# A change to a kernel

A Trainium2 kernel in raw Bass. Each change is traced through the code before it is run; then its result is given, and at the end why.

## The inputs

From the reference program:

~~~python
D_MODEL = 1024
BATCH = 1
SEQ = 512
DEPTH = 2
DEC_BATCH = 8
DEC_SEQ = 8
PAST_LEN = 4096
PAGE_SIZE = 128
POOL_WINDOWS = (2, 4, 8, 16)
POOL_GROUPS = 4
POOL_GW = D_MODEL // 16
POOL_W = POOL_GROUPS * POOL_GW
POOL_KEEP = max(POOL_WINDOWS) - 1
MLA_HEADS = 8
QK_NOPE = D_MODEL // 16
QK_ROPE = D_MODEL // 32
V_HEAD = D_MODEL // 16
Q_LORA = 3 * D_MODEL // 8
KV_LORA = D_MODEL // 4
ROPE_THETA = 10000.0
MLA_SCALE = (QK_NOPE + QK_ROPE) ** -0.5
Q_BLOCK = 128
GM_CHUNK = 128
GM_GROUPS = 4
GM_GC = D_MODEL // 16
GM_W = GM_GROUPS * GM_GC
D_FF = ((8 * D_MODEL // 3 + 255) // 256) * 256
CONV_W = 3
N_GATES = 3
IN_SIZES = (POOL_W, Q_LORA, KV_LORA, QK_ROPE, GM_W, GM_W, N_GATES * D_MODEL)
IN_COLS = sum(IN_SIZES)
IN_SPLITS = tuple(int(v) for v in np.cumsum(IN_SIZES)[:-1])
ALPHA = (2.0 * DEPTH) ** 0.25
BETA = (8.0 * DEPTH) ** -0.25
RMS_EPS = 1e-6
LN_EPS = 1e-5
kernel_name = "hybrid_pool_mla_gmlp_deepnorm_step"
~~~

The reference program's inputs, by name, type and shape:

~~~text
x_prompt: float32 [1, 512, 1024]
x_sample: float32 [8, 8, 1024]
cache_ckv: float32 [2, 320, 128, 256]
cache_kpe: float32 [2, 320, 128, 32]
state_pool: float32 [2, 8, 15, 256]
state_ffn: float32 [2, 8, 2, 5632]
page_table: int32 [8, 32]
w_in: float32 [2, 1024, 4512]
pool_w: float32 [2, 4, 64, 64]
pool_scale: float32 [2, 256]
w_pool_out: float32 [2, 256, 1024]
q_norm_g: float32 [2, 384]
w_uq: float32 [2, 384, 768]
kv_norm_g: float32 [2, 256]
w_uk: float32 [2, 256, 8, 64]
w_uv: float32 [2, 256, 8, 64]
w_mla_out: float32 [2, 512, 1024]
v_norm_g: float32 [2, 256]
v_norm_b: float32 [2, 256]
w_spatial: float32 [2, 4, 128, 128]
b_spatial: float32 [2, 4, 128]
w_gmlp_out: float32 [2, 256, 1024]
w_out: float32 [2, 1024, 1024]
ln1_g: float32 [2, 1024]
ln1_b: float32 [2, 1024]
w_up: float32 [2, 1024, 5632]
conv_w: float32 [2, 3, 5632]
conv_b: float32 [2, 5632]
w_down: float32 [2, 2816, 1024]
ln2_g: float32 [2, 1024]
ln2_b: float32 [2, 1024]
~~~

## The kernel

This version passes the check below. Parts that the changes do not touch are left out, as marked.

~~~python
from contextlib import ExitStack
import concourse.bass as bass
from concourse import mybir
F32 = mybir.dt.float32
F32R = mybir.dt.float32r
I32 = mybir.dt.int32
ALU = mybir.AluOpType
ACT = mybir.ActivationFunctionType
AX = mybir.AxisListType
P = 128
D = 1024
DT = D // P
SEQ = 512
DB, DS = 8, 8
NS = DB * DS
T = SEQ + NS
HT = T // 2
DEPTH = 2
PAGES = 32
WINDOWS = (2, 4, 8, 16)
KEEP = max(WINDOWS) - 1
HEADS, NOPE, ROPE, VH = 8, 64, 32, 64
QL, KL = 384, 256
QT, KT = QL // P, KL // P
FF = 2816
FT = FF // P
FH = FT // 2
SCALE = float((NOPE + ROPE) ** -0.5)
ALPHA = float((2.0 * DEPTH) ** 0.25)
RMS_EPS, LN_EPS = 1e-6, 1e-5
NEG = -1.0e30
KR0 = 256 + QL + KL
UV0 = KR0 + ROPE
GATE0 = UV0 + 512
EXTP = KEEP + SEQ
EXTS = KEEP + DS
EXT = EXTP + DB * EXTS
CVP, CVS = 2 + SEQ, 2 + DS
CV = CVP + DB * CVS
# ... lines 40 to 46 stand in the diff
UW = FH * P
WSTEP = 128
M_IN, M_UQ, M_MIX, M_OUT, M_FFN = 0, 6, 10, 34, 38
M_HALF = FH + DT // 2
NM = M_FFN + 2 * M_HALF
C_PS, C_QG, C_KG, C_VG, C_VB, C_1G, C_1B, C_2G, C_2B = 0, 2, 5, 7, 9, 11, 19, 27, 35
C_CW, C_CB = 43, 43 + 3 * 2 * FT
NPAR = C_CB + 2 * FT
N_STORES = 15
N_MEET = 6
CONST_COLS = [("ident", 128), ("rot", 128), ("cos", T), ("sin", T), ("triu", 128), ("cmask", 128),
# ... lines 58 to 69 stand in the diff
        top = [0]
        def region(nbytes):
            base = top[0]
            top[0] += (nbytes + 31) // 32 * 32
            return base
        r_x = region(DT * TB)
        r_xs = region(2 * DT * TB)
        r_m = region(2 * FH * TB)
        r_y = region(4 * TB)
        r_z = region(11 * TB)
        r_q = region(18432)
# ... lines 81 to 87 stand in the diff
            return nc.alloc_sbuf_tensor_at("m_" + name, shape, dt, offset=base + offset, align_bytes=4)
        X = at("X", [P, DT, T], F32, r_x)
        XH = at("XH", [P, DT, T], F32R, r_xs)
        XL = at("XL", [P, DT, T], F32R, r_xs + DT * TB)
        LSQ = at("LSQ", [P, DT, T], F32, r_xs + DT * TB)
        Z = at("Z", [P, 10, T], F32, r_z)
        XIO = at("XIO", [P, 5, D], F32, r_z)
        SQ = at("SQ", [P, 7, T], F32, r_xs)
        T1 = at("T1", [P, 2, EXT], F32, r_xs + 7 * TB)
        T2 = at("T2", [P, 2, EXT], F32, r_xs + 7 * TB + 2 * EXT * 4)
        DD = at("DD", [P, 2, T], F32, r_xs + 7 * TB + 4 * EXT * 4)
        PTO = at("PTO", [P, 2, 256], F32, r_xs + 9 * TB + 4 * EXT * 4)
        CQH = at("CQH", [P, QT, T], F32R, r_xs)
        CQL = at("CQL", [P, QT, T], F32R, r_xs + 3 * TB)
        QR = at("QR", [64, 4, T], F32, r_xs + 6 * TB)
        ROT = at("ROT", [P, T], F32, r_xs + 10 * TB)
        WUKN = at("WUKN", [P, KT, 512], F32, r_xs + 11 * TB)
        WKZH = at("WKZH", [P, 2, KL], F32R, r_xs + 30784)
        WKZL = at("WKZL", [P, 2, KL], F32R, r_xs + 32832)
# ... lines 107 to 109 left out
        CKH = at("CKH", [P, KT, T], F32R, r_m + 12 * TB)
        CKL = at("CKL", [P, KT, T], F32R, r_m + 14 * TB)
        KPF = at("KPF", [64, T], F32, r_m + 16 * TB)
        OAC = at("OAC", [P, DB, KL], F32, r_m + 17 * TB)
        CKS = at("CKS", [P, KT, NS], F32, r_m + 17 * TB + 8192)
        VN = at("VN", [NS, KL], F32, r_m + 17 * TB + 8704)
        o = r_m
        EX = at("EX", [P, 2, EXT], F32, o); o += 2 * EXT * 4
        RS = at("RS", [P, 3, T], F32, o); o += 3 * TB
# ... lines 119 to 123 left out
        STN = at("STN", [DB * KEEP, 256], F32, o); o += 1024
        BSP = at("BSP", [P, 2, P], F32, o); o += 1024
        PWB = at("PWB", [P, 2, P], F32, o); o += 1024
        assert o <= r_m + 12 * TB
# ... lines 128 to 144 stand in the diff
        NMX = at("NMX", [P, DB, 5], F32, o); o += DB * 5 * 4
        SU = at("SU", [P, DB, 4], F32, o); o += DB * 16
        AL = at("AL", [P, DB, 4], F32, o); o += DB * 16
        LR = at("LR", [P, DB], F32, o); o += DB * 4
# ... lines 149 to 154 left out
        o = r_xs
# ... lines 156 to 158 left out
        WUKH = at("WUKH", [P, KT, 512], F32R, o); o += 4096
        WUKL = at("WUKL", [P, KT, 512], F32R, o); o += 4096
        assert o <= r_xs + 2 * DT * TB
        KNH = at("KNH", [P, 4, SEQ], F32R, r_z)
# ... lines 163 to 167 left out
        MAX = at("MAX", [P, 2, 16, 2], F32, r_t + 4096)
        SUM = at("SUM", [P, 2, 16, 2], F32, r_t + 4096 + 256)
# ... lines 170 to 178 left out
        RN = at("RN", [P, T], F32, r_q + TB)
        FTS = at("FTS", [18, 2 * FH, P], F32, r_q + 2 * TB)
        SF = at("SF", [16, 2 * FF], F32, r_z)
        SFT = at("SFT", [P, 2 * FT, 16], F32, r_z + 22528)
        o = r_z
# ... lines 184 to 187 left out
        HX = at("HX", [P, T], F32, o); o += TB
        assert o <= r_z + 22528
        HH = at("HH", [P, FH, T], F32R, r_m)
        HL = at("HL", [P, FH, T], F32R, r_m + FH * TB)
        WS = at("WS", [P, 2, UW], F32, r_w)
        WH = at("WH", [P, 2, UW], F32R, r_w + 2 * UW * 4)
        WL = at("WL", [P, 2, UW], F32R, r_w + 4 * UW * 4)
        CST = at("CST", [P, CONST_W], F32, r_c)
# ... lines 196 to 205 stand in the diff
            col += n
        IDR = at("IDR", [P, P], F32R, r_q + 16384)
        CM3 = at("CM3", [P, 384], F32R, r_q + 16896)
        PS = ctx.enter_context(nc.psum_tensor("PS", [P, 8, 512], F32))
        CREDIT = {
            "w_lo": 2, "mm_done0": 1, "mm_done1": 1, "mm_free0": 1, "mm_free1": 1,
            "n_lo": DT, "pv_mm": RAWS, "o_acc": 1,
# ... lines 213 to 216 left out
        S = {}
        for names in (
                "w_landed0 w_landed1 w_hi w_lo",
                "mm_done0 mm_done1 mm_free0 mm_free1",
                "met_pe met_act met_dve past",
                "consts params par_mm table idx_ready x_in x_mm x_ready x_hi x_lo y_mm y_tok y_stored "
                "stored",
                "n_xs n_sum n_xc n_sq n_ss n_var n_std n_xn n_x n_hi n_lo",
                "pw_zero br_in qkv_sq v_sum v_centred v_sq ss br_var br_std v_scaled v_norm v_turned vt",
                "st_mm st_ev ws_mm wx8 bd_mm bdw dd ya_mm ya tl pool_tail pto sp_mm",
# ... lines 227 to 233 stand in the diff
                "a_s_mm a_max a_exp a_turned a_pt0 a_pt1 a_pv a_yb yt_mm yb_hi yb_lo",
                "xr_hi xr_lo y_hi y_lo m_sum m_hi m_lo",
                "sf_in sf_turned sft e_prefix0 e_prefix1 e_free0 e_free1 c_ready silu h_ready h_hi h_lo "
                "ft_mm ft_ev",
        ):
# ... lines 239 to 242 left out
        def landings(l, slot, u):
            return l * len(range(slot, NU2, RAWS)) + len(range(slot, u, RAWS))
        def meet(e, mine, l, k):
            e.drain().then_inc(S[mine], 1)
            for other in ("met_pe", "met_act", "met_dve"):
                e.wait_ge(S[other], l * N_MEET + k + 1)
# ... lines 249 to 253 left out
        def pair(par, rows=slice(0, P)):
            return PS[rows, 2 * par:2 * par + 2, 0:HT]
        def packed(par):
# ... lines 257 to 263 left out
        def _(sp):
# ... lines 265 to 272 left out
            sp.dma_start(CST[:, :], consts).then_inc(S["consts"], 16)
            sp.dma_start(XIO[:, 0:4, :], x_prompt.rearrange("o (k p) d -> p (o k) d", p=P))\
                .then_inc(S["x_in"], 16)
            sp.dma_start(XIO[0:NS, 4, :], x_sample.rearrange("b t d -> (b t) d"))\
                .then_inc(S["x_in"], 16)
            for l in range(DEPTH):
# ... lines 279 to 289 left out
            sp.wait_ge(S["y_stored"], 32)
        @block.gpsimd
        def _(pool):
            for name, n in CREDIT.items():
# ... lines 294 to 321 stand in the diff
        @block.scalar
        def _(act):
            def copy(out, in_):
                return nc.scalar.activation(out, in_, ACT.Copy)
# ... lines 326 to 329 left out
            act.dma_start(PTB[:, :], page_table.rearrange("b n -> (b n)").partition_broadcast(P))\
                .then_inc(S["table"], 16)
            for ll in range(DEPTH):
                row = 0
                for w in (pool_scale, q_norm_g, kv_norm_g, v_norm_g, v_norm_b, ln1_g, ln1_b, ln2_g, ln2_b):
                    n = w.shape[1] // P
                    act.dma_start(NPT[row:row + n, ll, 0, :], w[ll].rearrange("(n p) -> n p", p=P))\
                        .then_inc(S["params"], 16)
                    row += n
                taps = conv_w[ll].rearrange("k (n p) -> (k n) p", p=P)
                act.dma_start(NPT[:, ll, 1, :], taps[0:P]).then_inc(S["params"], 16)
                act.dma_start(NPT[0:4, ll, 2, :], taps[P:P + 4]).then_inc(S["params"], 16)
# ... lines 342 to 349 left out
            def norm(n, g0, b0):
# ... lines 351 to 355 left out
                for k in range(DT):
                    act.wait_ge(S["n_xn"], n * DT + k + 1)
                    nc.scalar.activation(X[:, k, :], X[:, k, :], ACT.Identity, bias=PAR[:, b0 + k:b0 + k + 1],
                                         scale=PAR[:, g0 + k:g0 + k + 1]).then_inc(S["n_x"], 1)
                    act.wait_ge(S["n_x"], n * DT + k + 1)
                    copy(XH[:, k, :], X[:, k, :]).then_inc(S["n_hi"], 1)
            for l in range(DEPTH):
# ... lines 363 to 386 left out
                for i in range(2):
                    ins = nc.scalar.activation(Z[:, 8 + i, :], Z[:, 8 + i, :], ACT.Identity,
                                               bias=PAR[:, C_VB + i:C_VB + i + 1],
                                               scale=PAR[:, C_VG + i:C_VG + i + 1])
                ins.then_inc(S["v_norm"], 1)
# ... lines 392 to 399 left out
                for i in range(2):
                    ins = nc.scalar.activation(h2(YA[:, i, :]), pair(i), ACT.Copy,
                                               scale=PAR[:, C_PS + i:C_PS + i + 1])
                ins.then_inc(S["ya"], 1)
# ... lines 404 to 418 left out
                act.wait_ge(S["kpe"], l + 1)
# ... lines 420 to 428 left out
                for h in range(2):
                    ins = copy(WUKT[:, 2 * h:2 * h + 2, :], PS[:, h, :].rearrange("p (n c) -> p n c", n=2))
                ins.then_inc(S["wukt"], 1)
# ... lines 432 to 436 left out
                copy(KTO[0:NS, 4, :], PS[0:NS, 7, 4 * ROPE:5 * ROPE]).then_inc(S["cto"], 1)
# ... lines 438 to 441 left out
                for dst, src in ((o_ckv_s, CTO), (o_kpe_s, KTO)):
                    act.dma_start(dst[bass.ds(l, 1)].rearrange("o b t c -> (o b t) c"), src[0:NS, 4, :])\
                        .then_inc(S["stored"], 16)
                copy(VN[:, :], CTO[0:NS, 4, :])
                act.wait_ge(S["wukt"], l + 1)
                act.wait_ge(S["wk_zero"], l + 1)
                with act.Fori(0, 4) as i:
                    act.wait_ge(S["qs_mm"], CREDIT["qs_mm"] + l * 4 + i)
                    for e in range(2):
                        half = slice(64 * e, 64 * e + 64)
                        ins = copy(WKZH[half, e, :],
                                   WUKT[half, bass.ds(i, 1), :].rearrange("p o c -> p (o c)"))
                    ins.then_inc(S["ws_hi"], 1)
                act.wait_ge(S["stored"], (l * N_STORES + 7) * 16)
                past(act)
                meet(act, "met_act", l, 2)
                act.dma_start(WUK2[:, :, :], w_uk[bass.ds(l, 1)].rearrange("o (k p) h n -> p (o k) (h n)", p=P))\
# ... lines 459 to 465 stand in the diff
                copy(PT[0:NS, :, :], PS[0:NS, 6, :].rearrange("p (t q) -> p t q", t=4)).then_inc(S["in_pt"], 1)
                def keys(u):
                    for half in range(2):
                        act.wait_ge(S["kt_mm"], (l * NU2 + u) * 4 + 2 * half + 1)
                        copy(KT2[:, half, 0, :], PS[:, 2 + 2 * half, :]).then_inc(S["kt_act"], 1)
                def probs(u):
                    act.wait_ge(S["p_turned"], l * NU2 + u + 1)
                    act.wait_ge(S["pv_mm"], CREDIT["pv_mm"] + l * NU2 + u)
                    if u == 0:
                        act.wait_ge(S["in_pv"], l + 1)
                    copy(PT[:, :, :], PS[:, 6, :].rearrange("p (j q) -> p j q", j=4)).then_inc(S["pt_ev"], 1)
# ... lines 477 to 484 stand in the diff
                    keys(u)
                    if u >= 1:
                        probs(u - 1)
                    exponentials(u)
                probs(NU2 - 1)
                act.wait_ge(S["cdf"], l + 1)
                nc.scalar.activation(CEX[:, :, :], CDF[:, :, :], ACT.Exp).then_inc(S["cex"], 1)
# ... lines 492 to 494 left out
                meet(act, "met_act", l, 3)
# ... lines 496 to 499 left out
                copy(IDR[:, :], C["ident"])
                for z in (0, 2):
                    nc.scalar.activation(CM3[:, z * P:(z + 1) * P], C["ident"], ACT.Copy, scale=0.0)
                copy(CM3[:, P:2 * P], C["cmask"]).then_inc(S["pre_hi"], 1)
# ... lines 504 to 511 left out
                def exponentials(u):
                    n = (u % 4 + 1) * P
                    act.wait_ge(S["a_max"], l * 16 + u + 1)
                    for e in range(2):
                        slot = 2 * (u % 2) + e
                        act.wait_ge(S["a_turned"], CREDIT["a_turned"] + l * 32 + 2 * u + e - 3)
                        nc.scalar.activation(PP[:, slot, 0:n], PS[:, slot, 0:n], ACT.Exp,
                                             bias=MAX[:, 1, u, e:e + 1], scale=SCALE,
                                             accum_out=SUM[:, 0, u, e:e + 1]).then_inc(S["a_exp"], 1)
# ... lines 521 to 579 left out
                for hf in range(2):
# ... lines 581 to 583 left out
                    for q, (t0, t1) in enumerate(((0, 8), (8, 16), (16, 22))):
                        act.wait_ge(S["ft_mm"], CREDIT["ft_mm"] + (l * 2 + hf) * 3 + q + 1)
                        bank = 4 + 2 * (q % 2)
                        for h in range(2):
                            a, z = t0 + 4 * h, min(t0 + 4 * h + 4, t1)
                            ins = copy(FTS[:, a:z, :], PS[0:18, bank + h, 0:(z - a) * P]
                                       .rearrange("p (n c) -> p n c", n=z - a))
                        ins.then_inc(S["ft_ev"], 1)
                    act.wait_ge(S["ft_ev"], CREDIT["ft_ev"] + (l * 2 + hf) * 3 + 3)
                    for par in range(2):
                        src = FTS[:, par * FH:(par + 1) * FH, :].rearrange("p n c -> p (n c)")
                        for dst, rows in ((o_ffn_p, slice(0, 2)), (o_ffn_s, slice(2, 18))):
                            act.dma_start(
                                dst[bass.ds(l, 1), :, :, bass.ds(hf * (FH * P) + par * FF, FH * P)]
                                .rearrange("o b k c -> (o b k) c"), src[rows]).then_inc(S["stored"], 16)
# ... lines 599 to 611 left out
        def _(pe):
# ... lines 613 to 630 left out
            def tile_of(l, u, wpar, m, par, kts, xh, xl, w=None, rows=P, parts=None, before=0, at0=0):
# ... lines 632 to 634 left out
                project(par, kts, w, xh, xl, rows, parts, before, at0).then_inc(S[f"mm_done{par}"], 1)
# ... lines 636 to 650 left out
            ident = C["ident"]
            pe.wait_ge(S["consts"], 16)
# ... lines 653 to 667 left out
            for l in range(DEPTH):
# ... lines 669 to 730 left out
                for u in range(2):
# ... lines 732 to 734 left out
                    for j in range(2):
                        tile_of(l, U_UQ + u, u, M_UQ + 2 * u + 1, j, QT, of(CQH), of(CQL),
                                w=lambda part, k: part[:, u, k * 384 + 256 + j * 64:k * 384 + 256 + (j + 1) * 64],
                                rows=64)
# ... lines 739 to 754 left out
                pe.wait_ge(S["kpe"], l + 1)
                for tt in range(5):
                    n = P if tt < 4 else NS
                    bank = 2 + tt // 2 if tt < 4 else 6
                    for ct in range(KT):
                        at0 = (tt % 2) * 256 + ct * P if tt < 4 else ct * P
                        pe.transpose(PS[0:n, bank, at0:at0 + P], Z[:, 3 + ct, tt * P:tt * P + n], ident)
                    mm = pe.transpose(PS[0:n, 7, tt * ROPE:(tt + 1) * ROPE], Z[0:ROPE, 5, tt * P:tt * P + n],
                                      ident[0:ROPE, 0:ROPE])
# ... lines 764 to 766 left out
                with pe.Fori(0, 4) as i:
# ... lines 768 to 770 left out
                    for e in range(2):
                        pe.matmul(PS[:, 5, e * NS:(e + 1) * NS], C["sel"][0:64, e * P:(e + 1) * P],
                                  tile(QPE, i)[:, SEQ:T], start=True, stop=True)
                        for ct in range(KT):
                            c = slice(ct * P, (ct + 1) * P)
                            mm = three(PS[:, 4, (2 * e + ct) * NS:(2 * e + ct + 1) * NS],
                                       WKZH[:, e, c], WKZL[:, e, c], qh, ql, True, True)
# ... lines 778 to 784 stand in the diff
                mm.then_inc(S["in_mm"], 1)
                def turn_keys(u):
                    pe.wait_ge(S[f"g_landed{u % RAWS}"], 32 * landings(l, u % RAWS, u + 1))
                    for half in range(2):
                        for ct in range(KT):
                            for j in range(4):
                                c = j * KL + ct * P
# ... lines 792 to 820 stand in the diff
                    for j in range(4):
                        for half in range(2):
# ... lines 823 to 843 stand in the diff
                values(NU2 - 1)
                pe.wait_ge(S["cmb"], l + 1)
                pe.matmul(PS[:, 0, 0:2 * DB], C["swap"], CMB[:, :, :].rearrange("p a b -> p (a b)"), start=True, stop=True)\
                    .then_inc(S["sw_mm"], 1)
                pe.wait_ge(S["dg"], l + 1)
                for ct in range(KT):
                    for b in range(DB):
                        mm = pe.matmul(PS[:, 4 + ct, b * NS:(b + 1) * NS], OAC[:, b, ct * P:(ct + 1) * P], DG[:, b, :],
                                       start=True, stop=True)
                    mm.then_inc(S["ol_mm"], 1)
                meet(pe, "met_pe", l, 3)
                pe.wait_ge(S["pre_lo"], 2 * l + 1)
                for i in range(4):
                    for ct in range(KT):
                        c = slice(i * P, (i + 1) * P)
                        mm = three(PS[:, i, :], WUKH[:, ct, c], WUKL[:, ct, c],
                                   CKH[:, ct, 0:SEQ], CKL[:, ct, 0:SEQ], ct == 0, ct == KT - 1)
# ... lines 861 to 978 left out
            pe.wait_ge(S["n_lo"], CREDIT["n_lo"] + 2 * DEPTH * DT)
# ... lines 980 to 988 left out
        def _(dve):
# ... lines 990 to 994 left out
            def norm(n):
# ... lines 996 to 999 left out
                for k in range(DT):
                    dve.scalar_tensor_tensor(out=h2(X[:, k, :]), in0=pair(2), scalar=-1.0 / D,
                                             in1=h2(X[:, k, :]), op0=ALU.mult, op1=ALU.add)\
                        .then_inc(S["n_xc"], 1)
                dve.wait_ge(S["n_ss"], n + 1)
                dve.tensor_scalar(h2(RN[:, :]), pair(3), 1.0 / D, LN_EPS, ALU.mult, ALU.add)\
# ... lines 1006 to 1009 left out
                for k in range(DT):
                    dve.tensor_tensor(X[:, k, :], X[:, k, :], RN[:, :], ALU.mult).then_inc(S["n_xn"], 1)
                    if k >= 2:
                        split(k - 2)
                split(DT - 2)
                split(DT - 1)
            dve.wait_ge(S["table"], 16)
# ... lines 1017 to 1033 stand in the diff
                dve.tensor_copy(PARS[:, ll, C_CW:C_CW + P], PS[:, 4 + ll, P:2 * P])
                ins = dve.tensor_copy(PARS[:, ll, C_CW + P:NPAR], PS[:, 4 + ll, 2 * P:2 * P + 48])
            ins.then_inc(S["idx_ready"], 1)
            for k in range(DT):
# ... lines 1038 to 1045 left out
            for l in range(DEPTH):
                dve.tensor_copy(PAR[:, :], PARS[:, bass.ds(l, 1), :].rearrange("p o n -> p (o n)"))
# ... lines 1048 to 1063 left out
                for i in range(2):
                    ins = dve.scalar_tensor_tensor(out=h2(Z[:, 8 + i, :]), in0=pair(2), scalar=-1.0 / 256,
                                                   in1=h2(Z[:, 8 + i, :]), op0=ALU.mult, op1=ALU.add)
                ins.then_inc(S["v_centred"], 1)
                dve.wait_ge(S["ss"], l + 1)
                for k, (bank, n, eps) in enumerate(((0, QL, RMS_EPS), (1, KL, RMS_EPS), (3, 256, LN_EPS))):
                    ins = dve.tensor_scalar(h2(RS[:, k, :]), pair(bank), 1.0 / n, eps, ALU.mult, ALU.add)
                ins.then_inc(S["br_var"], 1)
                dve.wait_ge(S["st_mm"], l + 1)
                for i in range(2):
                    ins = dve.tensor_copy(seqs(EX[:, i, EXTP:EXT], EXTS)[:, :, 0:KEEP],
                                          PS[:, 4, i * P:i * P + 120].rearrange("p (b k) -> p b k", b=DB))
                ins.then_inc(S["st_ev"], 1)
# ... lines 1077 to 1086 left out
                for i in range(2):
                    ins = dve.tensor_tensor(Z[:, 8 + i, :], Z[:, 8 + i, :], RS[:, 2, :], ALU.mult)
                ins.then_inc(S["v_scaled"], 1)
                dve.wait_ge(S["bd_mm"], l + 1)
                dve.tensor_tensor(BDW[:, :, :], PS[0:NS, 4, 0:256].rearrange("p (g c) -> p g c", g=4),
                                  C["bmask"][0:NS, :].rearrange("p (o c) -> p o c", o=1).to_broadcast([NS, 4, NS]),
                                  ALU.mult).then_inc(S["bdw"], 1)
# ... lines 1094 to 1107 left out
                for i in range(2):
                    for e, src in ((0, T1), (1, T2)):
# ... lines 1110 to 1113 left out
                        ins = dve.scalar_tensor_tensor(
# ... lines 1115 to 1118 left out
                ins.then_inc(S["dd"], 1)
                dve.drain()
                for i in range(2):
                    ins = dve.tensor_copy(T1[:, i, 0:DB * KEEP].rearrange("p (b k) -> p b k", b=DB),
                                          seqs(EX[:, i, EXTP:EXT], EXTS)[:, :, DS:EXTS])
                ins.then_inc(S["tl"], 1)
# ... lines 1125 to 1129 left out
                for i in range(2):
                    for e in range(2):
                        half = slice(64 * e, 64 * e + 64)
                        g = 2 * i + e
                        bias = BSP[half, i, :].rearrange("p (o t) -> p o t", o=1)
# ... lines 1135 to 1151 left out
                dve.tensor_tensor(Z[:, 5, :], Z[:, 5, :], ROT[:, :], ALU.add).then_inc(S["kpe"], 1)
# ... lines 1153 to 1174 left out
                with dve.Fori(0, 4) as i:
                    dve.wait_ge(S["ws_hi"], l * 4 + i + 1)
                    for e in range(2):
                        half = slice(64 * e, 64 * e + 64)
                        ins = lo(WKZL[half, e, :], WUKT[half, bass.ds(i, 1), :].rearrange("p o c -> p (o c)"),
                                 WKZH[half, e, :])
                    ins.then_inc(S["ws_lo"], 1)
                    dve.wait_ge(S["qs_mm"], CREDIT["qs_mm"] + l * 4 + i + 1)
                    for e in range(2):
                        for ct in range(KT):
                            dst = QSF[:, ct, :].rearrange("p (b h t) -> p b h t", b=DB, h=HEADS)
                            dst = dst[:, :, bass.ds(2 * i + e, 1), :].rearrange("p b o t -> p b (o t)")
                            c = (2 * e + ct) * NS
                            dve.tensor_copy(dst, PS[:, 4, c:c + NS].rearrange("p (b t) -> p b t", b=DB))
                        dst = QSP[:, :].rearrange("p (b h t) -> p b h t", b=DB, h=HEADS)
                        dst = dst[:, :, bass.ds(2 * i + e, 1), :].rearrange("p b o t -> p b (o t)")
                        ins = dve.tensor_copy(dst, PS[:, 5, e * NS:(e + 1) * NS]
                                              .rearrange("p (b t) -> p b t", b=DB))
                    ins.then_inc(S["qs_ev"], 1)
                meet(dve, "met_dve", l, 2)
                dve.memset(OAC[:, :, :], 0.0)
# ... lines 1196 to 1205 stand in the diff
                def by_half(e, tensor):
                    return tensor[64 * e:64 * e + 64]
                for e in range(2):
                    dve.tensor_copy(by_half(e, NMX)[:, e::2, 0], by_half(e, MXI)[:, :])
                def keys(u):
                    for half in range(2):
                        dve.wait_ge(S["kt_mm"], (l * NU2 + u) * 4 + 2 * half + 2)
                        dve.tensor_copy(KT2[:, half, 1, :], PS[:, 3 + 2 * half, :]).then_inc(S["kt_dve"], 1)
# ... lines 1214 to 1220 stand in the diff
                    dve.wait_ge(S["s_exp"], l * NU2 + u + 1)
                    dve.wait_ge(S["pv_mm"], CREDIT["pv_mm"] + l * NU2 + u + 1)
                    dve.wait_ge(S["o_acc"], CREDIT["o_acc"] + l * NU2 + u)
                    al = AL[:, b, j:j + 1]
                    dve.scalar_tensor_tensor(out=LR[:, b:b + 1], in0=LR[:, b:b + 1], scalar=al, in1=SU[:, b, j:j + 1],
                                             op0=ALU.mult, op1=ALU.add)
                    dve.scalar_tensor_tensor(out=OAC[:, b, :], in0=OAC[:, b, :], scalar=al, in1=PS[:, 7, 0:KL],
                                             op0=ALU.mult, op1=ALU.add).then_inc(S["o_acc"], 1)
                keys(0)
                maximum(0)
                dve.wait_ge(S["in_exp"], (l + 1) * 4)
# ... lines 1232 to 1241 stand in the diff
                    maximum(u)
                    accumulate(u - 1)
                accumulate(NU2 - 1)
                dve.tensor_copy(CMB[:, 0, :], NMX[:, :, 4])
# ... lines 1246 to 1255 left out
                dve.tensor_tensor(CDF[:, 0, :], CEX[:, 0, :], CMB[:, 1, :], ALU.mult)
                dve.tensor_tensor(CDF[:, 1, :], CEX[:, 1, :], swapped[:, 1, :], ALU.mult)
# ... lines 1258 to 1291 left out
                def weighted(u):
# ... lines 1293 to 1297 left out
                    dve.tensor_tensor(YBT[:, qt, i * P:(i + 1) * P].rearrange("p (e v) -> p e v", e=2),
                                      PS[:, 7, qt * P:(qt + 1) * P].rearrange("p (e v) -> p e v", e=2),
                                      SUM[:, 1, u, :].rearrange("p (e o) -> p e o", o=1).to_broadcast([P, 2, VH]),
                                      ALU.mult).then_inc(S["a_yb"], 1)
# ... lines 1302 to 1318 left out
                with dve.Fori(0, DT) as i:
# ... lines 1320 to 1339 left out
                    dve.tensor_tensor(MX[:, :], MX[:, :], MT[:, :], ALU.add).then_inc(S["m_sum"], 1)
# ... lines 1341 to 1346 left out
                with dve.Fori(0, DT // 2) as i:
                    for par in range(2):
                        dve.wait_ge(S[f"mm_done{par}"], CREDIT[f"mm_done{par}"] + l * NM + M_OUT + i + 1)
                        x = tile(X, 2 * i + par)
                        dve.scalar_tensor_tensor(out=h2(x), in0=h2(x), scalar=ALPHA, in1=pair(par),
                                                 op0=ALU.mult, op1=ALU.add).then_inc(S[f"mm_free{par}"], 1)
# ... lines 1353 to 1359 left out
                def up_tile(hf, j, width):
                    n0 = (l * 2 + hf) * FH + j
                    u0 = l * NU + U_FFN + U_HALF * hf + 2 * j
                    for par in range(2):
# ... lines 1364 to 1380 left out
                        dve.scalar_tensor_tensor(out=cc, in0=e[:, 0:CV - 2], scalar=tap(0), in1=cc,
                                                 op0=ALU.mult, op1=ALU.add).then_inc(S[f"e_free{par}"], 1)
# ... lines 1383 to 1418 left out
def _constants():
    import numpy as np
    c = {name: np.zeros((P, n), np.float32) for name, n in CONST_COLS}
    p, t = np.arange(P), np.arange(T)
    c["ident"][:] = np.eye(P)
    c["ones"][:] = 1.0
    for d in range(P):
        if d % ROPE < ROPE // 2:
            c["rot"][d + ROPE // 2, d] = -1.0
        else:
            c["rot"][d - ROPE // 2, d] = 1.0
    pos = np.where(t < SEQ, t, PAGES * 128 + (t - SEQ) % DS).astype(np.float32)
    half = ROPE // 2
    inv = np.float32(10000.0) ** (-np.arange(half, dtype=np.float32) / np.float32(half))
    ang = (pos[None, :] * inv[p % half][:, None]).astype(np.float32).astype(np.float64)
    c["cos"][:], c["sin"][:] = np.cos(ang), np.sin(ang)
    c["triu"][:] = p[:, None] <= p[None, :]
    c["cmask"][:] = np.where(p[None, :] <= p[:, None], 0.0, NEG)
    s = np.arange(NS)
    c["two_i"][:] = p[:, None] % NS == s[None, :]
    c["bmask"][0:NS] = s[:, None] // DS == s[None, :] // DS
    c["rep8"][0:DS] = np.arange(DS)[:, None] == s[None, :] % DS
    for e in range(2):
        c["sel"][0:64, e * P:(e + 1) * P] = np.arange(64)[:, None] == 32 * e + p[None, :] % 32
    for i in range(2):
        w = np.where(p < 64, WINDOWS[2 * i], WINDOWS[2 * i + 1])[:, None]
        c["ramp"][:, 16 * i:16 * i + 16] = w / np.minimum(np.arange(16)[None, :] + 1, w)
        c["invw"][:, i:i + 1] = 1.0 / w
    c["swap"][:] = p[:, None] == (p[None, :] + 64) % P
    b = 2 * np.arange(4)[None, :, None] + p[:, None, None] // 64
    allowed = (s[None, None, :] // DS == b) & (s[None, None, :] % DS <= (p % DS)[:, None, None])
    c["maskn"][:] = np.where(allowed, 0.0, NEG).reshape(P, 4 * NS)
    c["pmod"][:, 0] = p % 32
    c["residual"][:] = [ALPHA, 1.0]
    return np.concatenate([c[name] for name, _ in CONST_COLS], axis=1)
def _weight_units(w):
    import numpy as np
    out = np.zeros((DEPTH, NU, P, UW), np.float32)
    def put(l, u, *blocks):
        blocks = [b.reshape(-1, P, b.shape[1]).transpose(1, 0, 2) for b in blocks]
        flat = np.concatenate(blocks, axis=1).reshape(P, -1)
        out[l, u, :, 0:flat.shape[1]] = flat
    for l in range(DEPTH):
        w_in = w["w_in"][l]
        for m in range(7):
            put(l, U_IN + m, w_in[:, m * P:(m + 1) * P])
        put(l, U_IN + 7, np.tile(w_in[:, KR0:KR0 + ROPE], (1, 4)))
        for m in range(4):
            put(l, U_IN + 8 + m, w_in[:, UV0 + m * P:UV0 + (m + 1) * P])
        heads = w["w_uq"][l].reshape(QL, HEADS, NOPE + ROPE)
        for u in range(2):
            four = heads[:, 4 * u:4 * u + 4]
            put(l, U_UQ + u, np.concatenate([four[:, :, 0:NOPE].reshape(QL, 256),
                                             four[:, :, NOPE:].reshape(QL, 128)], axis=1))
        for i in range(DT):
            c = slice(i * P, (i + 1) * P)
            for g in range(3):
                put(l, U_MIX + 4 * i + g, w_in[:, GATE0 + g * D + i * P:GATE0 + g * D + (i + 1) * P])
            put(l, U_MIX + 4 * i + 3, w["w_pool_out"][l][:, c], w["w_mla_out"][l][:, c], w["w_gmlp_out"][l][:, c])
            put(l, U_OUT + i, w["w_out"][l][:, c])
        for hf in range(2):
            u0 = U_FFN + U_HALF * hf
            for j in range(FH):
                for par in range(2):
                    c0 = par * FF + hf * (FH * P) + j * P
                    put(l, u0 + 2 * j + par, w["w_up"][l][:, c0:c0 + P])
# ... lines 1485 to 1491 stand in the diff
         (DEPTH, DB, DS, ROPE), (DEPTH, 1, KEEP, 256), (DEPTH, DB, KEEP, 256), (DEPTH, 1, 2, 2 * FF),
         (DEPTH, DB, 2, 2 * FF), (DEPTH, DB, DS, 256)]
def kernel(**inputs):
    import numpy as np
    import concourse.bacc as bacc
# ... lines 1497 to 1505 stand in the diff
        args.append(nc.dram_tensor(f"in_{name}", a.shape, mybir.dt.from_np(a.dtype), kind="ExternalInput").ap())
    for i, shape in enumerate(_OUTS):
        args.append(nc.dram_tensor(f"out_{i}", shape, F32, kind="ExternalOutput").ap())
    build(nc, *args)
    r = run_bass_kernel_spmd(nc, [arrays], core_ids=[0])
    return tuple(r.results[0][f"out_{i}"] for i in range(len(_OUTS)))
~~~

## The check

Each version is built for the chip and then run in the instruction-level simulator with its race detector on. The run must end, and the outputs must be finite and agree with the reference within bounds. A version can fail by a data race, a semaphore race, a deadlock, NaN or inf, wrong values, a read of memory that it has not written, or a refusal by the build. The simulator fills memory that was never written with NaN and refuses most reads of bytes that still belong to an earlier tile.

## Change 1, to the kernel above

~~~diff
--- before.py
+++ after.py
@@ -40,7 +40,8 @@
 GP = 4
 NG = PAGES // GP
 NU2 = DB * NG // 2
-RAWS = 5
+RAWS = 4
+ROW = 4 * KL + P
 U_IN, U_UQ, U_MIX, U_OUT, U_FFN = 0, 12, 14, 46, 54
 U_HALF = 2 * FH + DT
 NU = U_FFN + 2 * U_HALF
@@ -58,12 +59,12 @@
               ("two_i", 64), ("bmask", 64), ("ones", 128), ("sel", 256), ("swap", 128), ("rep8", 64),
               ("ramp", 32), ("invw", 2), ("maskn", 256), ("pmod", 1), ("residual", 2)]
 CONST_W = sum(n for _, n in CONST_COLS)
-def build(nc, x_prompt, x_sample, cache_ckv, cache_kpe, state_pool, state_ffn, page_table,
+def build(nc, x_prompt, x_sample, cache_rows, state_pool, state_ffn, page_table,
           pool_w, pool_scale, q_norm_g, kv_norm_g, w_uk, w_uv, v_norm_g, v_norm_b, w_spatial, b_spatial,
           ln1_g, ln1_b, conv_w, conv_b, ln2_g, ln2_b, w_units, consts,
           y_prompt, y_sample, o_ckv_p, o_kpe_p, o_ckv_s, o_kpe_s, o_pool_p, o_pool_s,
           o_ffn_p, o_ffn_s, o_gv):
-    n_pool = cache_ckv.shape[1]
+    n_pool = cache_rows.shape[1] // 32
     ctx = ExitStack()
     with ctx:
         TB = T * 4
@@ -81,7 +82,7 @@
         r_w = region(6 * UW * 4)
         r_c = region(CONST_W * 4)
         r_p = region(3 * NPAR * 4)
-        r_i = region(4 * 64 * 4)
+        r_i = region(2 * 64 * 4)
         r_t = region(4608)
         base = (nc.sbuf_base + 31) // 32 * 32
         def at(name, shape, dt, offset):
@@ -128,17 +129,16 @@
         YA = at("YA", [P, 2, T], F32, r_y)
         YC = at("YC", [P, 2, T], F32, r_y + 2 * TB)
         YL = at("YL", [P, 4, T], F32R, r_y)
-        CTO = at("CTO", [P, 5, KL], F32, r_z + 6 * TB)
-        KTO = at("KTO", [P, 5, ROPE], F32, r_z + 6 * TB + 5 * KL * 4)
+        CTO = at("CTO", [P, 5, KL], F32, r_m + 17 * TB)
+        KTO = at("KTO", [P, 5, ROPE], F32, r_m + 17 * TB + 5 * KL * 4)
         OLS = at("OLS", [P, KT, 512], F32, r_q)
         WUKT = at("WUKT", [P, 4, KL], F32, r_q + 4096)
         WUV = at("WUV", [P, KT, 512], F32, r_q + 8192)
         QSF = at("QSF", [P, KT, 512], F32, r_q + 12288)
         QSP = at("QSP", [P, 512], F32, r_q + 16384)
-        RAW = [at(f"RAW{n}", [P, 2, 4 * KL], F32, r_xs + 8192 * n if n < 4 else r_z + 16384) for n in range(RAWS)]
-        PT = at("PT", [P, 4, P], F32, r_xs + 32768)
+        RAW = [at(f"RAW{n}", [P, 2, ROW], F32, r_z + 6 * TB if n == 0 else r_xs + 2 * ROW * 4 * (n - 1)) for n in range(RAWS)]
         KT2 = at("KT2", [P, 2, KT, 512], F32, r_z)
-        KPT = at("KPT", [P, 2, 2, GP, P], F32, r_z + 8192)
+        PT = at("PT", [P, 4, P], F32, r_z + 8192)
         DG = at("DG", [P, DB, NS], F32, r_z)
         PRB = at("PRB", [P, 512], F32, r_t)
         o = r_t + 2048
@@ -196,10 +196,9 @@
         PARS = at("PARS", [P, 2, NPAR], F32, r_p)
         PAR = at("PAR", [P, NPAR], F32, r_p + 2 * NPAR * 4)
         IDXS = at("IDXS", [P, 2, DB * NG], I32, r_i)
-        IDXK = at("IDXK", [P, 2, DB * NG], I32, r_i + 512)
         NPT = at("NPT", [P, 2, 3, P], F32, r_xs)
         PTB = at("PTB", [P, DB * PAGES], I32, r_xs + 3072)
-        PTF = at("PTF", [P, 2, 2, DB * NG], F32, r_xs + 4096)
+        PTF = at("PTF", [P, 2, DB * NG], F32, r_xs + 4096)
         col, C = 0, {}
         for name, n in CONST_COLS:
             C[name] = CST[:, col:col + n]
@@ -227,7 +226,7 @@
                 "wuk_in wuk_turned wukt wuv_in cq_hi cq_lo ck_hi kr_rot kpe qn_hi qn_lo rq_mm rq_ev "
                 "qpe ck_turned cto",
                 "wk_zero ws_hi ws_lo qs_mm qs_ev",
-                "g_landed0 g_landed1 g_landed2 g_landed3 g_landed4 kp_landed0 kp_landed1",
+                "g_landed0 g_landed1 g_landed2 g_landed3",
                 "in_mm in_max in_exp in_turned in_pt in_pv in_set kt_mm kt_act kt_dve s_mm s_max s_exp p_turned "
                 "pt_ev pv_mm o_acc cmb sw_mm cdf cex dg ol_mm ols",
                 "wuk2_in pre_hi pre_lo kn_mm kn_hi kn_lo v_mm v_ev",
@@ -294,28 +293,24 @@
                 pool.sem_inc(S[name], n)
             for l in range(DEPTH):
                 for other in ("met_pe", "met_act", "met_dve"):
-                    pool.wait_ge(S[other], l * N_MEET + 3)
+                    pool.wait_ge(S[other], l * N_MEET + 2)
                 past(pool)
                 for u in range(NU2):
                     b, j = u // 4, u % 4
+                    if u == 1:
+                        for other in ("met_pe", "met_act", "met_dve"):
+                            pool.wait_ge(S[other], l * N_MEET + 3)
+                    if 2 <= u < RAWS:
+                        pool.wait_ge(S["s_mm"], l * NU2 + u - 1)
                     pool.wait_ge(S["pv_mm"], CREDIT["pv_mm"] + l * NU2 + u - RAWS + 1)
                     past(pool)
                     for half in range(2):
                         g = b * NG + half * 4 + j
                         pool.indirect_dma_start(
                             RAW[u % RAWS][:, half, :], None,
-                            cache_ckv.rearrange("l n (p j) c -> (l n p) (j c)", j=4),
+                            cache_rows.rearrange("l n c -> (l n) c"),
                             bass.IndirectOffsetOnAxis(ap=IDXS[:, l, g:g + 1], axis=0))\
                             .then_inc(S[f"g_landed{u % RAWS}"], 16)
-                    if j == 0:
-                        for half in range(2):
-                            for pg in range(GP):
-                                g = b * NG + half * 4 + pg
-                                pool.indirect_dma_start(
-                                    KPT[:, b % 2, half, pg, :], None,
-                                    cache_kpe.rearrange("l n r t -> (l n r) t"),
-                                    bass.IndirectOffsetOnAxis(ap=IDXK[:, l, g:g + 1], axis=0))\
-                                    .then_inc(S[f"kp_landed{b % 2}"], 16)
                 for n in range(RAWS):
                     pool.wait_ge(S[f"g_landed{n}"], 32 * landings(l, n, NU2))
                 past(pool)
@@ -459,7 +454,7 @@
                     .then_inc(S["wuk2_in"], 16)
                 act.wait_ge(S["in_max"], l * 4 + 4)
                 for t in range(4):
-                    nc.scalar.activation(PRB[:, t * NS:(t + 1) * NS], PS[:, 0, t * NS:(t + 1) * NS], ACT.Exp,
+                    nc.scalar.activation(PRB[:, t * NS:(t + 1) * NS], PS[:, 7, t * NS:(t + 1) * NS], ACT.Exp,
                                          bias=MXI[:, t:t + 1], scale=-1.0,
                                          accum_out=SUI[:, t:t + 1]).then_inc(S["in_exp"], 1)
                 act.wait_ge(S["in_turned"], l + 1)
@@ -477,8 +472,9 @@
                 def exponentials(u):
                     b, j = u // 4, u % 4
                     act.wait_ge(S["s_max"], l * NU2 + u + 1)
-                    nc.scalar.activation(PRB[:, :], PS[:, 0, :], ACT.Exp, bias=NMX[:, b, j + 1:j + 2], scale=-1.0,
-                                         accum_out=SU[:, b, j:j + 1])
+                    nc.scalar.activation(PRB[:, :].rearrange("p (j k x) -> p k j x", j=4, k=2),
+                                         PS[:, 0:2, 0:256].rearrange("p k (j x) -> p k j x", j=4), ACT.Exp,
+                                         bias=NMX[:, b, j + 1:j + 2], scale=-1.0, accum_out=SU[:, b, j:j + 1])
                     nc.scalar.activation(AL[:, b, j:j + 1], NMX[:, b, j:j + 1], ACT.Exp,
                                          bias=NMX[:, b, j + 1:j + 2], scale=-1.0).then_inc(S["s_exp"], 1)
                 for u in range(NU2):
@@ -778,7 +774,7 @@
                     mm.then_inc(S["qs_mm"], 1)
                 meet(pe, "met_pe", l, 2)
                 for t in range(4):
-                    out, q = PS[:, 0, t * NS:(t + 1) * NS], slice(t * P, (t + 1) * P)
+                    out, q = PS[:, 7, t * NS:(t + 1) * NS], slice(t * P, (t + 1) * P)
                     for ct in range(KT):
                         pe.matmul(out, QSF[:, ct, q], CKS[:, ct, :], start=(ct == 0), stop=False)
                     mm = pe.matmul(out, QSP[0:ROPE, q], KPF[0:ROPE, SEQ:T], start=False, stop=True)
@@ -792,29 +788,33 @@
                                 mm = pe.transpose(PS[:, 2 + 2 * half + ct, j * P:(j + 1) * P],
                                                   RAW[u % RAWS][:, half, c:c + P], ident)
                             mm.then_inc(S["kt_mm"], 1)
+                def rope_scores(u, pages):
+                    q = slice(u // 4 * 64, (u // 4 + 1) * 64)
+                    for s in pages:
+                        rows = slice(32 * s, 32 * s + 32)
+                        for half in range(2):
+                            out = PS[64 * half:64 * half + 64, s // 2, 0:256].rearrange("p (j s m) -> p j s m", j=4, s=2)
+                            pe.matmul(out[:, :, s % 2, :], QSP[rows, q],
+                                      RAW[u % RAWS][rows, half, 4 * KL:ROW].rearrange("p (j m) -> p j m", j=4),
+                                      start=True, stop=False)
+                def nope_scores(u, ct):
+                    q = slice(u // 4 * 64, (u // 4 + 1) * 64)
+                    for k in range(2):
+                        for half in range(2):
+                            keys = KT2[:, half, ct, :].rearrange("p (j s m) -> p j s m", j=4, s=4)
+                            mm = pe.matmul(PS[64 * half:64 * half + 64, k, 0:256], QSF[:, ct, q], keys[:, :, 2 * k:2 * k + 2, :],
+                                           start=False, stop=(ct == KT - 1))
+                    return mm
                 def turn_probs(u):
                     pe.wait_ge(S["s_exp"], l * NU2 + u + 1)
                     for j in range(4):
                         mm = pe.transpose(PS[:, 6, j * P:(j + 1) * P], PRB[:, j * P:(j + 1) * P], ident)
                     mm.then_inc(S["p_turned"], 1)
                 def scores(u):
-                    b, j = u // 4, u % 4
-                    q = slice(b * 64, (b + 1) * 64)
-                    rows = slice(32 * j, 32 * j + 32)
-                    out = [PS[0:64, 0, :], PS[64:P, 0, :]]
                     pe.wait_ge(S["kt_act"], (l * NU2 + u) * 2 + 2)
-                    for half in range(2):
-                        pe.matmul(out[half], QSF[:, 0, q], KT2[:, half, 0, :], start=True, stop=False)
+                    nope_scores(u, 0)
                     pe.wait_ge(S["kt_dve"], (l * NU2 + u) * 2 + 2)
-                    for half in range(2):
-                        pe.matmul(out[half], QSF[:, 1, q], KT2[:, half, 1, :], start=False, stop=False)
-                    if j == 0:
-                        pe.wait_ge(S[f"kp_landed{b % 2}"], (l * (DB // 2) + b // 2 + 1) * 2 * GP * 16)
-                    for half in range(2):
-                        mm = pe.matmul(out[half].rearrange("p (j g m) -> p j g m", j=4, g=GP), QSP[rows, q],
-                                       KPT[rows, b % 2, half, :, :].rearrange("p g (j m) -> p j g m", j=4),
-                                       start=False, stop=True)
-                    mm.then_inc(S["s_mm"], 1)
+                    nope_scores(u, 1).then_inc(S["s_mm"], 1)
                 def values(u):
                     pe.wait_ge(S["pt_ev"], l * NU2 + u + 1)
                     pe.wait_ge(S["o_acc"], CREDIT["o_acc"] + l * NU2 + u)
@@ -823,21 +823,27 @@
                             mm = pe.matmul(PS[64 * half:64 * half + 64, 7, 0:KL], PT[:, j, 64 * half:64 * half + 64],
                                            RAW[u % RAWS][:, half, j * KL:(j + 1) * KL], start=(j == 0), stop=(j == 3))
                     mm.then_inc(S["pv_mm"], 1)
+                pe.wait_ge(S["g_landed0"], 32 * landings(l, 0, 1))
+                rope_scores(0, (0, 2))
                 turn_keys(0)
                 pe.wait_ge(S["in_exp"], (l + 1) * 4)
                 for t in range(4):
                     mm = pe.transpose(PS[0:NS, 6, t * P:(t + 1) * P], PRB[:, t * NS:(t + 1) * NS], ident)
                 mm.then_inc(S["in_turned"], 1)
+                rope_scores(0, (1, 3))
                 scores(0)
                 pe.wait_ge(S["in_pt"], l + 1)
-                pe.wait_ge(S["kt_act"], l * NU2 * 2 + 2)
                 for t in range(4):
-                    mm = pe.matmul(PS[:, (7, 1, 2, 4)[t], 0:KL], PT[0:NS, t, :], VN[:, :], start=True, stop=True)
+                    mm = pe.matmul(PS[:, 7 - t // 2, t % 2 * KL:(t % 2 + 1) * KL], PT[0:NS, t, :], VN[:, :], start=True, stop=True)
                 mm.then_inc(S["in_pv"], 1)
-                pe.wait_ge(S["in_set"], l + 1)
                 for u in range(1, NU2):
                     turn_keys(u)
+                    pe.wait_ge(S["s_exp"], l * NU2 + u)
+                    rope_scores(u, (0, 2))
+                    if u == 1:
+                        pe.wait_ge(S["in_set"], l + 1)
                     turn_probs(u - 1)
+                    rope_scores(u, (1, 3))
                     scores(u)
                     values(u - 1)
                 turn_probs(NU2 - 1)
@@ -1017,17 +1023,14 @@
             dve.wait_ge(S["consts"], 16)
             for r in range(GP):
                 quad = slice(32 * r, 32 * r + 32)
-                dve.tensor_copy(PTF[quad, 0, 0, :], PTB[quad, :].rearrange("p (n r) -> p n r", r=GP)[:, :, r])
-                dve.tensor_copy(PTF[quad, 0, 1, :].rearrange("p (a s) -> p a s", s=GP),
-                                PTB[quad, :].rearrange("p (a j s) -> p a j s", j=4, s=GP)[:, :, r, :])
+                dve.tensor_copy(PTF[quad, 0, :], PTB[quad, :].rearrange("p (n r) -> p n r", r=GP)[:, :, r])
             dve.drain()
             for ll in range(1, -1, -1):
-                dve.tensor_scalar(PTF[:, ll, :, :], PTF[:, 0, :, :], 32.0, C["pmod"], ALU.mult, ALU.add)
-                dve.drain()
-            dve.tensor_scalar(PTF[:, 1, :, :], PTF[:, 1, :, :], float(n_pool * 32), None, ALU.add)
+                dve.tensor_scalar(PTF[:, ll, :], PTF[:, 0, :], 32.0, C["pmod"], ALU.mult, ALU.add)
+                dve.drain()
+            dve.tensor_scalar(PTF[:, 1, :], PTF[:, 1, :], float(n_pool * 32), None, ALU.add)
             dve.drain()
-            dve.tensor_copy(IDXS[:, :, :], PTF[:, :, 0, :])
-            dve.tensor_copy(IDXK[:, :, :], PTF[:, :, 1, :])
+            dve.tensor_copy(IDXS[:, :, :], PTF[:, :, :])
             for ll in range(DEPTH):
                 dve.wait_ge(S["par_mm"], ll + 1)
                 dve.tensor_copy(PARS[:, ll, 0:C_CW], PS[:, 4 + ll, 0:C_CW])
@@ -1196,10 +1199,10 @@
                 dve.memset(LR[:, :], 0.0)
                 dve.memset(NMX[:, :, :], -NEG)
                 dve.wait_ge(S["in_mm"], l + 1)
-                dve.tensor_tensor(PS[:, 0, 0:4 * NS], PS[:, 0, 0:4 * NS], C["maskn"], ALU.add)
+                dve.tensor_tensor(PS[:, 7, 0:4 * NS], PS[:, 7, 0:4 * NS], C["maskn"], ALU.add)
                 dve.drain()
                 for t in range(4):
-                    out = PS[:, 0, t * NS:(t + 1) * NS]
+                    out = PS[:, 7, t * NS:(t + 1) * NS]
                     dve.tensor_scalar(out, out, -SCALE, None, ALU.mult, ALU.min,
                                       accum_out=MXI[:, t:t + 1]).then_inc(S["in_max"], 1)
                 dve.drain()
@@ -1214,7 +1217,7 @@
                 def maximum(u):
                     b, j = u // 4, u % 4
                     dve.wait_ge(S["s_mm"], l * NU2 + u + 1)
-                    dve.tensor_scalar(PS[:, 0, :], PS[:, 0, :], -SCALE, NMX[:, b, j:j + 1], ALU.mult, ALU.min,
+                    dve.tensor_scalar(PS[:, 0:2, 0:256], PS[:, 0:2, 0:256], -SCALE, NMX[:, b, j:j + 1], ALU.mult, ALU.min,
                                       accum_out=NMX[:, b, j + 1:j + 2]).then_inc(S["s_max"], 1)
                 def accumulate(u):
                     b, j = u // 4, u % 4
@@ -1232,10 +1235,10 @@
                 for e in range(2):
                     dve.tensor_copy(by_half(e, LR)[:, e::2], by_half(e, SUI)[:, :])
                 dve.wait_ge(S["in_pv"], l + 1)
-                for t in range(4):
+                for k in range(2):
                     for e in range(2):
-                        ins = dve.tensor_copy(by_half(e, OAC)[:, 2 * t + e, :],
-                                              by_half(e, PS)[:, (7, 1, 2, 4)[t], 0:KL])
+                        dve.tensor_copy(by_half(e, OAC)[:, 4 * k + e:4 * k + e + 3:2, :],
+                                        by_half(e, PS)[:, 7 - k, :].rearrange("p (t c) -> p t c", t=2))
                 dve.drain().then_inc(S["in_set"], 1)
                 for u in range(1, NU2):
                     keys(u)
@@ -1485,7 +1488,7 @@
             for i in range(DT):
                 put(l, u0 + 2 * FH + i, w["w_down"][l][hf * (FH * P):(hf + 1) * (FH * P), i * P:(i + 1) * P])
     return out.reshape(DEPTH * NU, P, UW)
-_INS = ["x_prompt", "x_sample", "cache_ckv", "cache_kpe", "state_pool", "state_ffn", "page_table",
+_INS = ["x_prompt", "x_sample", "cache_rows", "state_pool", "state_ffn", "page_table",
         "pool_w", "pool_scale", "q_norm_g", "kv_norm_g", "w_uk", "w_uv", "v_norm_g", "v_norm_b",
         "w_spatial", "b_spatial", "ln1_g", "ln1_b", "conv_w", "conv_b", "ln2_g", "ln2_b"]
 _OUTS = [(1, SEQ, D), (DB, DS, D), (DEPTH, 4, 128, KL), (DEPTH, 4, 128, ROPE), (DEPTH, DB, DS, KL),
@@ -1497,9 +1500,11 @@
     from concourse.bass_utils import run_bass_kernel_spmd
     nc = bacc.Bacc("TRN2", target_bir_lowering=False, num_devices=1)
     arrays, args = {}, []
-    kpe = np.asarray(inputs["cache_kpe"])
-    kpe = kpe.reshape(DEPTH, -1, 32, 4, ROPE).transpose(0, 1, 4, 3, 2).reshape(DEPTH, -1, ROPE, 128)
-    packed = {"cache_kpe": np.ascontiguousarray(kpe), "w_units": _weight_units({k: np.asarray(v) for k, v in inputs.items()}), "consts": _constants()}
+    ckv, kpe = np.asarray(inputs["cache_ckv"]), np.asarray(inputs["cache_kpe"])
+    rows = np.concatenate([ckv.reshape(DEPTH, -1, 32, 4 * KL),
+                           kpe.reshape(DEPTH, -1, 32, 4, ROPE).transpose(0, 1, 4, 3, 2).reshape(DEPTH, -1, ROPE, P)], axis=3)
+    packed = {"cache_rows": np.ascontiguousarray(rows.reshape(DEPTH, -1, ROW)),
+              "w_units": _weight_units({k: np.asarray(v) for k, v in inputs.items()}), "consts": _constants()}
     for name in _INS + ["w_units", "consts"]:
         a = packed[name] if name in packed else np.ascontiguousarray(inputs[name])
         arrays[f"in_{name}"] = a
~~~

### Trace

1. The hunks in order.
 - RAWS 5→4; ROW = 4·256+128 = 1152.
 - `cache_rows` replaces two caches; `n_pool` is its row count // 32.
 - `r_i` halves to 512 bytes.
 - CTO/KTO move to `r_m + 17 * TB`; RAW0 goes to `r_z + 6 * TB`, RAW1-3 to `r_xs`; PT to `r_z + 8192`; KPT goes.
 - IDXK goes; PTF shrinks.
 - Semaphores `g_landed4`, `kp_landed0/1` go.
 - Gather 0 starts one meet earlier; u=1 waits for the later meet; u=2,3 wait on `s_mm`.
 - New-token scores move from bank 0 to bank 7; their values go to banks 7 and 6.
 - Past scores use banks 0 and 1, 256 columns each; `exponentials` and `maximum` read both.
 - PE splits scores into `rope_scores` and `nope_scores`.
 - The OAC seeding copy and the host packing change.

2. Does the ring fit? TB = 576·4 = 2304. A RAW slot is 2·1152·4 = 9216 bytes. RAW0 covers r_z+13824 to 23040, inside 11·TB = 25344. RAW1-3 cover r_xs 0 to 27648, inside 36864. KT2 ends at r_z+8192 and PT at 10240, below RAW0. IDXS needs 2·64·4 = 512 bytes, exactly `r_i`. These placements are disjoint.

3. Does moved CTO overlap live data? CTO plus KTO take 5120+640 = 5760 bytes, under OAC's 8192, before CKS at +8192 and VN at +8704. OAC's memset follows `meet(dve, "met_dve", l, 2)`. ACT copies VN from CTO and waits `(l * N_STORES + 7) * 16` on `stored` before that meet. The memset therefore finds CTO finished. Earlier tenants lie partly in omitted lines.

4. Is early gather 0 safe? Pool waits for value `l * N_MEET + 2`, meet k=1. RAW0's bytes held CTO in the old version, but RAW0 is longer. In the printed interval PE reads Z tiles 3 to 5, which end at 6·TB. Any use of tiles 6 to 9 there would be in omitted lines. RAW1 reuses CQH/WKZH space and is issued at u=1 after meet k=2.

5. Ring counts. `pv_mm` starts at 4. At u=0 Pool needs 0+0-4+1+4 = 1, met; at u=3 it needs 4, met; at u=4 it needs 5, meaning values(0) completed; at u=31 it needs 32, meaning values(27). Each is the previous tenant of its slot. Slot 0 has landings u=0,4,...,28, eight per layer, 32 increments each. The wait for turn_keys(4) is 64. Two half gathers share one semaphore, but PE waits for their full sum and the next pair needs the slot freed.

6. Do the new `s_mm` waits loop? u=2 needs s_mm 1, from scores(0), which needs only gather 0 and the new-token work. u=3 needs 2, from scores(1), which needs gather 1, already issued. No cycle arises.

7. Is the row content right? Partition 32s+m holds row page·32+m. CKV part: j·256+c, token 4m+j. Rope part: on partition 32s+r, columns j·32+m from transpose(0,1,4,3,2). KT2 columns are j·128+32s+m. `rope_scores` puts s in bank s//2, position (j, s%2, m); `nope_scores` selects `2 * k:2 * k + 2` into the same positions. ACT writes PRB through `(j k x)`, restoring j·128+k·64+x. Shapes agree: 64×4×32 for rope, 64×256 for nope, 2×4×64 for exp.

8. New-token path: scores in bank 7 are masked, maximised and exponentiated there. PE waits `in_exp` at 4(l+1) before transposing into bank 6 and `in_pt` before overwriting bank 6 with values. t=0,1 give bank 7, t=2,3 bank 6. DVE k=0,e=0 writes batches 0,2; k=1,e=1 writes 5,7, matching 2t+e. PE waits `in_set` before turn_probs(0) reuses bank 6, and before values(0) reuses bank 7. This path closes.

9. Could row tiles collide in one PSUM bank? The Trainium skill's PSUM page says different row tiles must not write one bank together. Pages (0,2) go to banks 0 and 1, as do (1,3). For u=0 the transposes of turn_keys(0) stand between the calls; for u≥1 turn_probs does. Those full-row transposes occupy the row groups, and matmuls complete in program order. Reuse of banks 0 and 1 at u=1 waits `s_exp` ≥ l·32+1, after exp(0) and hence maximum(0).

10. Do the accumulation bits survive? Every rope matmul has `start=True, stop=False`; every nope matmul has `start=False`. Take u=0, half=0, bank 0. Page s=0 writes columns j·64+0..31 (0-31, 64-95, 128-159, 192-223), rows 0-63, clearing the bank's bits on quadrants 0,1 and setting these columns. Then page s=1 writes columns 32-63, 96-127, 160-191, 224-255, again with `start=True`.
 The PSUM page of the Trainium skill states that such a matmul clears the bits of the whole 2 KiB bank on the quadrants written, whichever bytes it names. Data remains, but page 0's columns now have clear bits.

11. Follow it on. `nope_scores(0, 0)` writes all 256 columns with `start=False`. Page 1's columns have bits set and add. Page 0's are clear, so the product overwrites the rope part and sets the bits; ct=1 then adds. In bank 1, page 3 does the same to page 2; half=1 does it on quadrants 2,3. Result: pages s=0 and s=2 carry only the nope product. At u=1, at u=16 and at u=31 the order (0,2), (1,3), nope is identical, so half of all past keys lose the rope term. No later line restores it.

12. What does the loss produce? All scores remain finite and written; max and sum stay consistent with the wrong scores. Exponentials, LR and OAC are then a softmax over scores missing 32 of 96 dimensions for half the past keys. It flows through OLS to the sample output in both layers. No wait or build rule is broken.

13. Weighing: storage, ring, semaphores, and the bank split close on printed lines, except that early RAW0 and CTO's earlier tenants lean on omitted ones. The second `start=True` per bank is certain on every schedule, and by the PSUM page it raises no error on the chip, only different numbers. The remaining doubt is whether the bounds notice a changed softmax over 4096 cached tokens. The forecast is finite, wrong sample outputs.

Verdict before the run: it gives wrong values (chance of passing: 14 in 100).

### Result

The version failed with a data race.

~~~text
PsumBankConflict: PSUM bank conflict (core 0): PE WRITE(PS) and the earlier PE WRITE(PS) both use PSUM bank 0, partitions 0-31, and nothing orders them: the earlier instruction is PE instruction #931 and engine PE is only synchronized with PE instructions through #930. PSUM collision: two Tensor Engine matmuls from different row tiles (stationary operands at SBUF partitions 0 and 32, tiling mode 32x64) write the same PSUM bank quadrant (partitions 0-63 and 0-63) without ordering. The PE array runs different row tiles of one tiling mode concurrently; on trn2 this is NRT error 1004 (PSUM_COLLISION) at 4 or more fp32 columns per matmul and silently wrong sums at 1-2 columns.
Prior Instruction I-3840 :  PE Matmult wait:S[s_g_landed0]>=32 out=[dt.float32@PS_set:[[4096, 64], [64, 4], [1, 32]]] in=[dt.float32@m_RAW0_96_set+1024:[[2304, 32], [1, 128]], dt.float32@m_QSP_95_set:[[512, 32], [1, 64]]] start_tensor_calc=True stop_tensor_calc=False tile_size=(32, 64) tile_position=(0, 0) 
Current Instruction I-3866 :  PE Matmult out=[dt.float32@PS_set+32:[[4096, 64], [64, 4], [1, 32]]] in=[dt.float32@m_RAW0_96_set+74752:[[2304, 32], [1, 128]], dt.float32@m_QSP_95_set+16384:[[512, 32], [1, 64]]] start_tensor_calc=True stop_tensor_calc=False tile_size=(32, 64) tile_position=(32, 0) 
~~~

## Trying a fix

The message names two PE matmuls into PSUM bank 0, partitions 0-63, both tiling 32x64: I-3840, QSP rows from 0 (page s=0), and I-3866, QSP rows from 32 (s=1). The changed `rope_scores` calls issue these row tiles. Step 9 took the transposes between them as the order, but no wait completes #931; PE stays synchronized only through #930. Pages 2 and 3 repeat this in bank 1, and every `u` repeats both. PE can wait for an increment issued after the first call: `in_turned` at `u` 0, `p_turned` afterwards; both sit on the intervening transposes and keep the page split. Steps 10-11 found a second fault in the same call: pages 1 and 3 also use `start=True`. They need `False`, overwriting their clear columns while preserving pages 0 and 2.

~~~diff
--- before.py
+++ after.py
@@ -797,5 +797,5 @@
                             pe.matmul(out[:, :, s % 2, :], QSP[rows, q],
                                       RAW[u % RAWS][rows, half, 4 * KL:ROW].rearrange("p (j m) -> p j m", j=4),
-                                      start=True, stop=False)
+                                      start=(s % 2 == 0), stop=False)
                 def nope_scores(u, ct):
                     q = slice(u // 4 * 64, (u // 4 + 1) * 64)
@@ -831,4 +831,5 @@
                     mm = pe.transpose(PS[0:NS, 6, t * P:(t + 1) * P], PRB[:, t * NS:(t + 1) * NS], ident)
                 mm.then_inc(S["in_turned"], 1)
+                pe.wait_ge(S["in_turned"], l + 1)
                 rope_scores(0, (1, 3))
                 scores(0)
@@ -844,4 +845,5 @@
                         pe.wait_ge(S["in_set"], l + 1)
                     turn_probs(u - 1)
+                    pe.wait_ge(S["p_turned"], l * NU2 + u)
                     rope_scores(u, (1, 3))
                     scores(u)
~~~

The waits count increments PE has already issued: l + 1 for `in_turned`, and l * NU2 + u after `turn_probs(u - 1)`. Neither adds a cycle, and matmuls complete in order, so pages 0 and 2 have finished. The single start per bank and quadrant keeps all rope terms for the later additions. Main risks are a check that dislikes starting columns with clear bits, and a storage race in omitted lines around early RAW0. Chance of passing: 80 in 100.

The patched version passed the check.

The run confirms that the two waits and the `start` change pass together, though the patched version was not run on a chip. Neither the waits nor the `start` change was tested alone. The patch cures the conflict with real completion waits and keeps the page split. It gives up some overlap: the odd pages wait for the transposes behind the even pages as well, where an increment on the last even-page matmul would be enough. The printed lines show no other place to mend.

## Why change 1 failed

The Trainium skill's PSUM page decides the conflict: software must synchronize writes to one bank from different row tiles. Before the change each unit used one 32-row tile in bank 0, and the `s_exp` wait in `turn_probs(u - 1)` stood before the next unit's. Chip harm is unclear: at u=0, 16 key transposes and 4 probability transposes stand between the even and the odd pages, and for u≥1 only 4 probability transposes do; matmuls complete in program order, and no chip run settles it.

The trace in hindsight. Step 9 raised the right question and closed it wrongly: "Those full-row transposes occupy the row groups, and matmuls complete in program order." It took queue order as enough, against the PSUM rule that it had cited. Looking for a semaphore increment from PE after the even pages, and for a wait on it before `(1, 3)`, would have found increments but no such wait. For u=0 the wait on `in_exp` rests on `in_mm`, whose matmul precedes the even pages; for u≥1 `turn_probs(u - 1)` waits only on the previous unit's `s_exp`, and the `in_set` wait at u=1 rests on `in_pv`, which also precedes that unit's even pages.

Steps 10 and 11 name a second fault that the PSUM page supports: the odd page's `start=True` clears the even page's bits. Its effect was not seen, because the conflict stopped the run first. The patched version lacks it, through `start=(s % 2 == 0)`. Step 12's "No wait or build rule is broken" and step 13's claim that the bank split closes were false. Step 4 also names a wrong tenant, without effect on the result: RAW1 ends at r_xs+9216 and lies on CQH and part of CQL, while WKZH starts at r_xs+30784, above RAW1-3.

To carry over. Check separately that, among accumulation groups open at once in a bank and quadrant, only the first matmul issued there has `start=True`.
